# A change to a kernel

A Trainium2 kernel in raw Bass. Each change is traced through the code before it is run; then its result is given, and at the end why.

## The inputs

From the reference program:

~~~python
D_MODEL = 1024
BATCH = 1
SEQ = 512
DEPTH = 2
DEC_BATCH = 8
DEC_SEQ = 16
PAST_LEN = 1024
CHUNK = 64
N_MIXERS = 2
N_GLA_LAYERS = (DEPTH + 1) // 2
N_GDN_LAYERS = DEPTH // 2
DEEPNORM_ALPHA = (2.0 * DEPTH) ** 0.25
DEEPNORM_BETA = (8.0 * DEPTH) ** -0.25
LN_EPS = 1e-5
RMS_EPS = 1e-6
L2_EPS = 1e-6
FFN_RES = 0.5
GLA_HEADS = 4
GLA_DK = D_MODEL // 2 // GLA_HEADS
GLA_DV = D_MODEL // GLA_HEADS
GLA_GATE_RANK = 16
GLA_GATE_TAU = 16.0
GLA_QK_W = GLA_HEADS * GLA_DK
GLA_V_W = GLA_HEADS * GLA_DV
GLA_IN = 2 * GLA_QK_W + 2 * GLA_V_W
GDN_HEAD_DIM = 128
GDN_QK_HEADS = D_MODEL // GDN_HEAD_DIM
GDN_V_HEADS = 2 * GDN_QK_HEADS
GDN_KEY_W = GDN_QK_HEADS * GDN_HEAD_DIM
GDN_VAL_W = GDN_V_HEADS * GDN_HEAD_DIM
GDN_CONV = 4
GDN_CONV_DIM = 2 * GDN_KEY_W + GDN_VAL_W
GDN_IN = GDN_CONV_DIM + GDN_VAL_W + 2 * GDN_V_HEADS
D_FF = ((8 * D_MODEL // 3 + 127) // 128) * 128
kernel_name = 'hybrid_gla_gdn_macaron_stream_step'
~~~

The reference program's inputs, by name, type and shape:

~~~text
x_prompt: float32 [1, 512, 1024]
x_sample: float32 [8, 16, 1024]
state_gla: float32 [8, 1, 4, 128, 256]
state_gdn: float32 [8, 1, 16, 128, 128]
state_gdn_conv: float32 [8, 1, 3, 4096]
ln_g: float32 [2, 3, 1024]
ln_b: float32 [2, 3, 1024]
ffn1_w_gu: float32 [2, 1024, 5632]
ffn1_w_d: float32 [2, 2816, 1024]
ffn2_w_gu: float32 [2, 1024, 5632]
ffn2_w_d: float32 [2, 2816, 1024]
gla_w_in: float32 [1, 1024, 3072]
gla_w_a1: float32 [1, 1024, 16]
gla_w_a2: float32 [1, 16, 512]
gla_b_a: float32 [1, 512]
gla_norm_g: float32 [1, 256]
gla_w_o: float32 [1, 1024, 1024]
gdn_w_in: float32 [1, 1024, 6176]
gdn_conv_w: float32 [1, 4, 4096]
gdn_a_log: float32 [1, 16]
gdn_dt_bias: float32 [1, 16]
gdn_norm_g: float32 [1, 128]
gdn_w_o: float32 [1, 2048, 1024]
~~~

## The kernel

This version passes the check below. Parts that the changes do not touch are left out, as marked.

~~~python
from contextlib import ExitStack
import numpy as np
import concourse.bass as bass
from concourse import mybir
F32 = mybir.dt.float32
F32R = mybir.dt.float32r
U32 = mybir.dt.uint32
ALU = mybir.AluOpType
ACT = mybir.ActivationFunctionType
P = 128
D = 1024
KT = D // P
SEQ = 512
STREAMS, SLEN = 8, 16
TOK = SEQ + STREAMS * SLEN
TT = TOK // P
HALF = TOK // 2
PT = SEQ // P
# ... lines 19 to 21 left out
GROUPS = (8, 7, 7)
N_FFN = 2 * DEPTH
GLA_HEADS = 4
# ... lines 25 to 41 left out
CH_GLA = GLA_HEADS * 6 + KT
# ... lines 43 to 56 left out
def constants():
    t = np.arange(P)
    row, col = t[:, None], t[None, :]
    out = np.zeros((P, N_LOADED), np.float32)
    out[:, C_ID:C_ID + P] = row == col
    out[:, C_ONES:C_ONES + P] = 1.0
    for at, n in ((C_L128, P), (C_L64, GLA_CHUNK), (C_L16, SLEN)):
        out[:, at:at + P] = (row <= col) & (row // n == col // n)
    out[:, C_NEG128:C_NEG128 + P] = np.where(out[:, C_L128:C_L128 + P] > 0, 0.0, NEG)
    out[:, C_NEG16:C_NEG16 + P] = np.where(out[:, C_L16:C_L16 + P] > 0, 0.0, NEG)
    out[:, C_BO16:C_BO16 + P] = row // SLEN == col // SLEN
# ... lines 68 to 76 left out
    for r in range(2):
        out[:, C_PAR + r] = t // SLEN % 2 == r
        out[:, C_PCOL + r * P:C_PCOL + (r + 1) * P] = col // SLEN % 2 == r
    return out
def build(nc, wstream, x_in, consts, ln_cols, w_a1, w_a2, b_a, norm_cols, w_ab, a_dt, conv_w, hist_in,
          gla_s, gdn_s, y_out, gla_p_out, gdn_p_out, hist_out, gla_s_out, gdn_s_out):
    with ExitStack() as ctx:
        def sb(name, shape, dt=F32):
            return ctx.enter_context(nc.sbuf_tensor(name, shape, dt))
# ... lines 86 to 88 left out
        hh = sb("hh", [P, 8, TOK], F32R)
        hl = sb("hl", [P, 8, TOK], F32R)
        raw = sb("raw", [P, 2, D])
        wh = sb("wh", [P, 2, D], F32R)
        wl = sb("wl", [P, 2, D], F32R)
        cs = sb("cs", [P, N_CONST])
        lnc = sb("lnc", [P, DEPTH * 3, 2, KT])
        nrm = sb("nrm", [P, 4])
# ... lines 97 to 104 left out
        gem = ctx.enter_context(nc.psum_tensor("gem", [P, 2, 2, 512], F32))
# ... lines 106 to 114 left out
        def const(at, n=P):
# ... lines 116 to 121 left out
        class Signal:
            def __init__(self, name, per=1, by=1, before=0):
                self.sem = ctx.enter_context(nc.semaphore(name))
                self.per, self.by = per, by
                self.before = before
            def at(self, step, j=0):
                return (number(step) * self.per + (j + 1 + self.before)) * self.by
        class Tile:
            def __init__(self, b, per, i, j):
                self.n = i * per + (b + j)
                self.half = i * (per // 2) + (b + j) // 2
        def tile(b, per, i, j):
            return b + per * i + j if isinstance(i, int) else Tile(b, per, i, j)
        def number(T):
            return T.n if isinstance(T, Tile) else T
        def half(T):
            return T // 2 if isinstance(T, int) else T.half
        loaded = [Signal("chunk_loaded_even", by=16), Signal("chunk_loaded_odd", by=16)]
        hi_ready = Signal("chunk_hi_ready")
        lo_ready = Signal("chunk_lo_ready")
        tile_done = Signal("tile_done")
        evacuated = [Signal("even_tile_evacuated"), Signal("odd_tile_evacuated")]
# ... lines 144 to 146 left out
        base, first_tile = {}, 0
        for kind, occ in PLAN:
            base[kind, occ] = first_tile
# ... lines 150 to 152 left out
        def load_start(sp):
# ... lines 154 to 157 left out
            for dst, src in ((cs[:], consts[:, 0:N_CONST]), (neg_in, consts[:, N_CONST:N_LOADED]), (lnc[:], ln_cols),
                             (nrm[:], norm_cols)):
                sp.dma_start(dst, src).then_inc(inputs_loaded.sem, inputs_loaded.by)
        N_IN = 4
        def pe_tile(pe, T, par, kts, rh, rl, before=None):
            if not (isinstance(T, int) and T < 2):
                pe.wait_ge(evacuated[par].sem, evacuated[par].at(half(T) - 1))
            pe.wait_ge(lo_ready.sem, lo_ready.at(T))
            for k in range(kts):
                if before:
                    before(k)
                w_hi, w_lo = wh[:, par, k * P:(k + 1) * P], wl[:, par, k * P:(k + 1) * P]
                for n, (w, r) in enumerate(((w_hi, rh), (w_hi, rl), (w_lo, rh))):
                    for s in range(2):
                        mm = pe.matmul(gem[:, par, s, 0:HALF], w, r[:, k, s * HALF:(s + 1) * HALF],
                                       start=(k == 0 and n == 0), stop=(k == kts - 1 and n == 2))
            mm.then_inc(tile_done.sem, tile_done.by)
        def slot(par):
            return gem[:, par, :, 0:HALF]
        def halves(ap):
            return ap.rearrange("p (s n) -> p s n", s=2)
        def act_split(act, T, par):
            if isinstance(T, int) and T + 2 >= N_CHUNKS:
                return
            nxt = half(T) + 1
            act.wait_ge(loaded[par].sem, loaded[par].at(nxt))
            if not (isinstance(T, int) and T < 0):
                act.wait_ge(tile_done.sem, tile_done.at(T))
            act.copy(wh[:, par, :], raw[:, par, :]).then_inc(hi_ready.sem, hi_ready.by)
# ... lines 187 to 200 left out
        def in_line(n, body):
            for i in range(n):
                body(i)
        def sp_supply(sp):
            with sp.Fori(1, N_CHUNKS // 2) as i:
                for par in range(2):
                    T = tile(0, 2, i, par)
                    sp.wait_ge(lo_ready.sem, lo_ready.at(T) - 2)
                    sp.dma_start(raw[:, par, :], wstream[number(T)]).then_inc(loaded[par].sem, loaded[par].by)
        def pool_supply(pool, first, end):
            def body(i):
                for par in range(2):
                    T = tile(first, 2, i, par)
                    pool.wait_ge(hi_ready.sem, hi_ready.at(T))
                    pool.tensor_tensor(wl[:, par, :], raw[:, par, :], wh[:, par, :].bitcast(F32),
                                              ALU.subtract)\
                       .then_inc(lo_ready.sem, lo_ready.by)
# ... lines 218 to 223 left out
        def ffn_parts(occ):
            b, f0 = base["ffn", occ], 0
            for g, n in enumerate(GROUPS):
# ... lines 227 to 229 left out
        def pe_ffn(pe, occ):
            for g, n, f0, b_up, b_down in ffn_parts(occ):
                def up(i):
                    if g == 0 and isinstance(i, int) and i == 0:
                        return pe_first_pair(pe, "ffn", occ)
                    for par in range(2):
                        pe_tile(pe, tile(b_up, 2, i, par), par, KT, xh, xl)
                in_line(n, up)
                def down(i):
                    for par in range(2):
                        def need(k):
                            if k == 0:
                                pe.wait_ge(hid_lo.sem, hid_lo.at(f0 + n - 2))
                            if k == n - 1:
                                pe.wait_ge(hid_lo.sem, hid_lo.at(f0 + n - 1))
                        pe_tile(pe, tile(b_down, 2, i, par), par, n, hh, hl, before=need)
                in_line(KT // 2, down)
        def act_ffn(act, occ):
            for g, n, f0, b_up, b_down in ffn_parts(occ):
                def up(i):
                    T = tile(b_up, 2, i, 0)
                    act.wait_ge(tile_done.sem, tile_done.at(T))
                    act_split(act, T, 0)
                    if not (isinstance(T, int) and T < 2):
                        act.wait_ge(evacuated[1].sem, evacuated[1].at(half(T) - 1))
                    act.activation(halves(gate), slot(0), ACT.Silu).then_inc(evacuated[0].sem, evacuated[0].by)
                    act_split(act, tile(b_up, 2, i, 1), 1)
                loop(act, n, up, peel_first=(occ == 0 and g == 0))
                last = g == len(GROUPS) - 1
                def down(i):
                    for par in range(2):
                        T = tile(b_down, 2, i, par)
                        act_split(act, T, par)
                        if last:
                            act_square(act, ("ffn", occ), T, par, i)
                loop(act, KT // 2, down, peel_first=last, peel_last=(b_down + KT == N_CHUNKS))
        def dve_ffn(dve, occ):
            for g, n, f0, b_up, b_down in ffn_parts(occ):
                def up(i):
                    T = tile(b_up, 2, i, 1)
                    dve.wait_ge(evacuated[0].sem, evacuated[0].at(half(T)))
                    dve.wait_ge(tile_done.sem, tile_done.at(T))
                    if not (isinstance(i, int) and f0 + i < 1):
                        dve.wait_ge(hid_lo.sem, hid_lo.at(f0 + i - 1))
                    dve.tensor_tensor(halves(hid), halves(gate), slot(1), ALU.mult)\
                       .then_inc(evacuated[1].sem, 1)
                    dve.wait_ge(evacuated[1].sem, evacuated[1].at(half(T)))
                    dve.tensor_copy(hh[:, i, :], hid).then_inc(hid_hi.sem, 1)
                    dve.wait_ge(hid_hi.sem, hid_hi.at(f0 + i))
                    dve.tensor_tensor(hl[:, i, :], hid, hh[:, i, :].bitcast(F32), ALU.subtract)\
                       .then_inc(hid_lo.sem, 1)
                loop(dve, n, up, peel_first=(occ == 0 and g == 0))
                dve_down(dve, ("ffn", occ), b_down, 2.0 * ALPHA if g == 0 else 1.0,
# ... lines 283 to 285 left out
        def act_square(act, ph, T, par, i):
            k = i * 2 + (KT * LN_OF[ph] + par)
            act.wait_ge(evacuated[par].sem, evacuated[par].at(half(T)))
# ... lines 289 to 291 left out
        def dve_down(dve, ph, b_down, scale, stats):
            def body(i):
                for par in range(2):
                    T = tile(b_down, 2, i, par)
                    xt = x[:, i * 2 + par, :]
                    dve.wait_ge(tile_done.sem, tile_done.at(T))
                    dve.scalar_tensor_tensor(out=halves(xt), in0=halves(xt), scalar=scale, in1=slot(par),
                                             op0=ALU.mult, op1=ALU.add).then_inc(evacuated[par].sem, 1)
                    if not stats:
                        continue
                    k = i * 2 + (KT * LN_OF[ph] + par)
                    dve.wait_ge(evacuated[par].sem, evacuated[par].at(half(T)))
# ... lines 304 to 327 left out
        def pe_ln(pe, ph):
# ... lines 329 to 335 left out
            for j, (b, dg) in enumerate(((0, diag_r), (2, diag_n))):
                flat = dg.rearrange("p t n -> p (t n)")
                pe.wait_ge(diag_ready.sem, diag_ready.at(L, j))
                for s in range(2):
                    mm = pe.matmul(msc[:, b + s, 0:HALF], ones, flat[:, s * HALF:(s + 1) * HALF], start=True, stop=True)
# ... lines 341 to 353 left out
        def dve_ln(dve, ph):
# ... lines 355 to 379 left out
            for k in range(KT):
                dve.tensor_tensor(halves(norm_a[:, k % 2, :]), halves(x[:, k, :]), msc[:, 0:2, 0:HALF], ALU.mult)\
# ... lines 382 to 387 left out
                dve.tensor_tensor(halves(norm_b[:, k % 2, :]), halves(norm_a[:, k % 2, :]), msc[:, 2:4, 0:HALF],
# ... lines 389 to 395 left out
        def xsplit_wait(pe, kind, occ):
            prev = PLAN.index((kind, occ)) - 1
            def need(k, part):
                if prev < 0:
                    pe.wait_ge(start_split.sem, start_split.at(k, part))
                elif part == 0:
                    pe.wait_ge(xh_ready.sem, xh_ready.at(LN_OF[PLAN[prev]], k))
                else:
                    pe.wait_ge(xl_ready.sem, xl_ready.at(LN_OF[PLAN[prev]], k))
            return need
        start_split.per = 2
        flat = msc[:].rearrange("p b n -> p (b n)")
        pair = [flat[:, 0:TOK], flat[:, 2 * 512:2 * 512 + TOK]]
        def tiles5(ap):
            return ap.rearrange("p (t n) -> p t n", t=TT)
        def col(t, n=P):
            return slice(t * n, (t + 1) * n)
        def bc(ap, n):
            return ap.unsqueeze(2).broadcast_to([P, ap.shape[1], n])
        def transposes(pe, out, src, signal):
            for t in range(TT):
                mm = pe.transpose(out[:, col(t)], src[:, col(t)], ident)
            mm.then_inc(signal.sem, signal.by)
        def pe_tile_parts(pe, T, par, parts, need=None):
            if parts[0] == 0:
                if not (isinstance(T, int) and T < 2):
                    pe.wait_ge(evacuated[par].sem, evacuated[par].at(half(T) - 1))
                pe.wait_ge(lo_ready.sem, lo_ready.at(T))
            for k in parts:
                w_hi, w_lo = wh[:, par, col(k)], wl[:, par, col(k)]
                for n, (w, r) in enumerate(((w_hi, xh), (w_lo, xh), (w_hi, xl))):
                    if need and n != 1:
                        need(k, n // 2)
                    for s in range(2):
                        mm = pe.matmul(gem[:, par, s, 0:HALF], w, r[:, k, s * HALF:(s + 1) * HALF],
                                       start=(k == 0 and n == 0), stop=(k == KT - 1 and n == 2))
            if parts[-1] == KT - 1:
                mm.then_inc(tile_done.sem, tile_done.by)
        def by_column_groups(pe, w):
            for s in range(2):
                for r in range(2):
                    for j in range(NROW):
                        mm = pe.matmul(msc[ROWS * j:ROWS * (j + 1), s, 0:HALF], w[:, NROW * r + j, :],
                                       x[:, NROW * r + j, s * HALF:(s + 1) * HALF], start=r == 0, stop=r == 1,
                                       skip_group_check=True)
            return mm
        def pe_first_pair(pe, kind, occ):
            need, b = xsplit_wait(pe, kind, occ), base[kind, occ]
            for k in range(KT // 2):
                pe_tile_parts(pe, b, 0, [k], need)
# ... lines 446 to 461 stand in the diff
                    T = tile(b_down, 2, i, par)
                    act_split(act, T, par)
                    if stats:
                        act_square(act, ph, T, par, i)
            loop(act, KT // 2, down, peel_first=stats, peel_last=(b_down + KT == N_CHUNKS))
        a_in = [view(j * TOK, TOK) for j in range(4)]
        a_z = [view((4 + j) * TOK, TOK) for j in range(2)]
# ... lines 469 to 487 left out
        gla = {n: Signal("gla_" + n, per=p) for n, p in dict(
            rank_mm=1, rank=1, logit_mm=TT, logit_act=3 * TT, la=TT, zeroed=1,
            lah=1, bc_mm=1, bs=1, v_mm=2, v=2, exp=2, kdiff=1, kexp=1, dec=3, ke_mm=1, ke=1, att_mm=1, att=1,
            s_zero=1, u_mm=NCK, o_mm=NCK, state=NCK, o=TT, qm=1, vx=1, su_mm=1, s_dec=1, s_new=2,
            sq=1, ss=1, std=1, rs=1, on=1, og_mm=2, og=2, split=2, mid=1).items()}
# ... lines 493 to 497 left out
        def gla_tile(i, j):
            return tile(base["gla", 0] + 4, 6, i, GLA_ORDER.index(j))
        def pe_gla(pe, occ):
            b = base["gla", 0]
            L = LN_OF["ffn", 0]
            def first(j):
                pe_tile_parts(pe, b + j, j % 2, range(KT))
# ... lines 505 to 510 left out
            for t in range(TT):
# ... lines 512 to 514 left out
                pe.matmul(bank, a_rank[:, col(t)], a_w2, start=True, stop=False)
                pe.matmul(bank, ones[0:1, :], a_b[0:1, :], start=False, stop=True).then_inc(gla["logit_mm"].sem, gla["logit_mm"].by)
                if t:
                    pe_tile_parts(pe, b + 2, 0, range(2 * t - 2, 2 * t))
            first(3)
            def body(i, last=False):
                h = i
                def parts(a, b):
                    for n in range(a, b):
# ... lines 524 to 529 stand in the diff
                    mm = pe.matmul(flat[:, col(t)], a_lah[:, t, :], const(C_L64 if t < PT else C_L16),
                                   start=True, stop=True)
                mm.then_inc(gla["bc_mm"].sem, gla["bc_mm"].by)
                parts(7, 9)
                pe.wait_ge(evacuated[0].sem, evacuated[0].at(half(v_tile(i, 2))))
                transposes(pe, pair[1], a_in[2], gla["v_mm"])
                pe.wait_ge(gla["bs"].sem, gla["bs"].at(h))
                pe.wait_ge(evacuated[1].sem, evacuated[1].at(half(v_tile(i, 3))))
                transposes(pe, pair[0], a_in[3], gla["v_mm"])
                parts(9, 14)
                pe.wait_ge(gla["dec"].sem, gla["dec"].at(h, 2))
                pe.wait_ge(gla["v"].sem, gla["v"].at(h, 1))
                transposes(pe, pair[0], a_kd, gla["ke_mm"])
                for t in range(TT):
                    mm = pe.matmul(pair[1][:, col(t)], a_ki[:, col(t)], a_qd[:, col(t)], start=True, stop=True)
                mm.then_inc(gla["att_mm"].sem, gla["att_mm"].by)
                parts(14, 16)
                pe.wait_ge(gla["ke"].sem, gla["ke"].at(h))
                pe.wait_ge(gla["att"].sem, gla["att"].at(h))
                for n in range(NCK):
# ... lines 550 to 568 left out
                    if n < 7:
                        parts(16 + 3 * n, 19 + 3 * n)
                parts(37, 40)
# ... lines 572 to 583 left out
                parts(40, 43)
# ... lines 585 to 589 left out
                                   a_vx[two, :, :].rearrange("p r n -> p (r n)"), start=True, stop=True)
                mm.then_inc(gla["su_mm"].sem, gla["su_mm"].by)
                parts(43, 48)
                pe.wait_ge(gla["on"].sem, gla["on"].at(h))
                pe.wait_ge(gla["s_new"].sem, gla["s_new"].at(h, 1))
                for d in range(2):
                    for t in range(TT):
                        mm = pe.transpose(pair[d][:, col(t)], a_o[:, t, d * P:(d + 1) * P], ident)
# ... lines 598 to 604 stand in the diff
            with eng.Fori(0, GLA_HEADS - 1) as i:
                body(i)
            body(GLA_HEADS - 1, last=True)
        def act_gla(act, occ):
            b = base["gla", 0]
            def copy_in(T, par, j):
                act.wait_ge(tile_done.sem, tile_done.at(T))
                act.copy(halves(a_in[j]), slot(par)).then_inc(evacuated[par].sem, evacuated[par].by)
# ... lines 613 to 615 left out
            act.copy(halves(a_rank), msc[:, 0:2, 0:HALF])\
# ... lines 617 to 630 left out
            def body(i, last=False):
                h = i
                def tile_out(n):
                    j, par = GLA_ORDER[n], n % 2
                    if last and j < 4:
                        return
                    T = gla_tile(i, j)
                    act.wait_ge(tile_done.sem, tile_done.at(T))
                    if j >= 4:
                        act.activation(halves(a_z[j - 4]), slot(par), ACT.Silu).then_inc(evacuated[par].sem, evacuated[par].by)
                    else:
                        act.copy(halves(a_in[j]), slot(par)).then_inc(evacuated[par].sem, evacuated[par].by)
                    act_split(act, T, par)
                act.dma_start(a_sin.rearrange("p s d n -> p s (d n)"), gla_s[h]).then_inc(a_sld.sem, a_sld.by)
                act.wait_ge(gla["v_mm"].sem, gla["v_mm"].at(h, 0))
                act.copy(a_vt[:, :, 0:P], tiles5(pair[1])).then_inc(gla["v"].sem, gla["v"].by)
                act.wait_ge(gla["v_mm"].sem, gla["v_mm"].at(h, 1))
                act.copy(a_vt[:, :, P:2 * P], tiles5(pair[0])).then_inc(gla["v"].sem, gla["v"].by)
# ... lines 649 to 653 left out
                tile_out(0)
                act.wait_ge(gla["ke_mm"].sem, gla["ke_mm"].at(h))
                act.copy(a_ket, tiles5(pair[0])).then_inc(gla["ke"].sem, gla["ke"].by)
                tile_out(1)
                for n in range(NCK):
# ... lines 659 to 661 left out
                    if n in (2, 5):
                        tile_out(2 if n == 2 else 3)
                tile_out(4)
# ... lines 665 to 674 left out
                tile_out(5)
# ... lines 676 to 680 left out
            act_projection(act, ("gla", 0), b + GLA_HEADS * 6, stats=True)
        def dve_gla(dve, occ):
            b = base["gla", 0]
# ... lines 684 to 689 left out
            def body(i, last=False):
# ... lines 691 to 694 left out
                dve.tensor_copy(a_bs, pair[0]).then_inc(gla["bs"].sem, gla["bs"].by)
# ... lines 696 to 706 left out
                dve.wait_ge(evacuated[1].sem, evacuated[1].at(half(v_tile(i, 1))))
# ... lines 708 to 717 left out
                dve.copy_predicated(a_att[:, 0:PT, :], over_tiles(const(C_L64), PT).bitcast(U32),
                                    tiles5(pair[1])[:, 0:PT, :])
                dve.copy_predicated(a_att[:, PT, :], const(C_L16).bitcast(U32), pair[1][:, SEQ:TOK])\
                   .then_inc(gla["att"].sem, gla["att"].by)
# ... lines 722 to 756 left out
                for d in range(2):
                    dve.wait_ge(gla["og_mm"].sem, gla["og_mm"].at(h, d))
                    dve.wait_ge(evacuated[d].sem, evacuated[d].at(half(gla_tile(i, 4 + d))))
                    if d:
                        dve.wait_ge(gla["split"].sem, gla["split"].at(h, 0))
                    dve.scalar_tensor_tensor(out=a_og, in0=pair[d], scalar=nrm[:, d:d + 1], in1=a_z[d],
# ... lines 763 to 766 left out
            dve_down(dve, ("gla", 0), b + GLA_HEADS * 6, ALPHA, stats=True)
        split_hi = Signal("mixed_hi_ready")
        def split_hidden(dve, src, slot_pair, d, step, S):
            to = slot_pair * 2 + d
            k = step * 2 + (d + (0 if S is gla else 2 * GLA_HEADS))
            dve.wait_ge(S["og"].sem, S["og"].at(step, d))
            dve.tensor_copy(hh[:, to, :], src).then_inc(split_hi.sem, 1)
            dve.wait_ge(split_hi.sem, k + 1)
            dve.tensor_tensor(hl[:, to, :], src, hh[:, to, :].bitcast(F32), ALU.subtract)\
               .then_inc(S["split"].sem, S["split"].by)
        NU = 2 * TT
        d_in = [view(j * TOK, TOK) for j in range(4)]
        d_xp, d_acc = view(4 * TOK, XPW), view(4 * TOK + XPW, XPW)
        AT = 4 * TOK + 2 * XPW
        d_qk = view(AT + TOK, TOK)
        d_qt = view(AT, TT, P)
        d_z = [view(AT, TOK), d_qk]
# ... lines 784 to 792 left out
        d_og = [view(AT - NU * P, TOK), view(AT - NU * P + TOK, TOK)]
# ... lines 794 to 832 left out
        gdn = {n: Signal("gdn_" + n, per=p) for n, p in dict(
            ab_part=1, ab=1, ab_mm=1, gates=7, gact=5, cum_mm=1, cact=3, copied=1, zero=1, cum=1, neg=1, conv_h=1,
            hq=1, qk_mm=2, sq=NU, ss=1, std=1, rs=2, qt=1, kt=1, v_mm=2, v=2, kq_mm=2, kq=2, kk_mm=1, kk=2, qkm_mm=1,
            qkm=1, dt_mm=2, dt=2, att=2, m=2, ml=2, p_mm=12, p=12, y_mm=12, t=10, u=14, ex=2, cleared=2,
            s_zero=1, ks_mm=PT, km=1, f_mm=1, w=TT, a=TT, ke=TT, tw_mm=TT, vn=TT, o_mm=TT, o=TT, su_mm=PT, state=PT,
            vx=1, ssu_mm=1, s_dec=2, s_new=2, osq=NU, oss=1, ostd=1, ors=1, on=1, og_mm=2, og=2, split=2).items()}
        d_param = Signal("gdn_params_loaded", by=16)
        d_sld = Signal("gdn_state_loaded", by=16)
        d_sst = Signal("gdn_state_stored", per=2, by=16, before=1)
        gdn["og"].before = 2
        conv_step = Signal("conv_step", per=4)
# ... lines 844 to 850 stand in the diff
        QUADS = [slice(ROWS * q, ROWS * (q + 1)) for q in range(NROW)]
        def gdn_start(s_half):
            return base["gdn", 0] + 4 + s_half * (4 * 6 + KT)
        def gdn_tile(hf, i, n, last):
            return tile(gdn_start(hf), 6, i, n - 4 if last else n)
        def unit(v, t):
            return TT * v + t
        def units(v, n=TT):
# ... lines 859 to 865 left out
        def bank4(v, j, q, at=0, n=ROWS):
            return msc[q, 2 * v + j, at:at + PT * n].rearrange("p (t n) -> p t n", t=PT)
        def pe_gdn(pe, occ):
            b = base["gdn", 0]
            L = LN_OF[PLAN[PLAN.index(("gdn", 0)) - 1]]
            def first(j):
                pe_tile_parts(pe, b + j, j % 2, range(KT))
# ... lines 873 to 878 left out
            pe_tile_parts(pe, b + 2, 0, range(0, 2))
            pe.wait_ge(gdn["ab"].sem, gdn["ab"].at(0))
            for t in range(TT):
                mm = pe.matmul(msc[:, 2, col(t, ROWS)], d_ab[:, col(t)], const(C_EYE, ROWS), start=True, stop=True)
            mm.then_inc(gdn["ab_mm"].sem, gdn["ab_mm"].by)
            pe_tile_parts(pe, b + 2, 0, range(2, KT))
# ... lines 885 to 891 left out
            for s in range(STREAMS):
                mm = pe.matmul(msc[:, 3, s * 16:(s + 1) * 16],
                               cs[:, C_M8 + s:C_M8 + s + 1].broadcast_to([P, P]), d_gq[:, 0, PT, :],
                               start=True, stop=True)
            mm.then_inc(gdn["cum_mm"].sem, gdn["cum_mm"].by)
            first(3)
            pe.wait_ge(gdn["neg"].sem, gdn["neg"].at(0))
            pe.wait_ge(gdn["cact"].sem, gdn["cact"].at(0, 2))
# ... lines 900 to 908 stand in the diff
                transposes(pe, pair[0], d_in[0], gdn["qk_mm"])
                pe.wait_ge(gdn["og"].sem, gdn["og"].at(s - 1, 1))
                pe.wait_ge(conv_act.sem, conv_act.at(s * 4 + 1))
                transposes(pe, pair[1], d_in[1], gdn["qk_mm"])
                parts(1, 8)
                for j, free in ((0, gdn["qt"]), (1, gdn["kt"])):
                    pe.wait_ge(conv_act.sem, conv_act.at(s * 4 + 2 + j))
                    pe.wait_ge(free.sem, free.at(s))
                    transposes(pe, pair[j], d_in[2 + j], gdn["v_mm"])
                parts(8, 9)
                pe.wait_ge(gdn["v"].sem, gdn["v"].at(s, 0))
                transposes(pe, pair[0], d_qt.rearrange("p t n -> p (t n)"), gdn["kq_mm"])
                pe.wait_ge(gdn["v"].sem, gdn["v"].at(s, 1))
                transposes(pe, pair[1], d_kt.rearrange("p t n -> p (t n)"), gdn["kq_mm"])
                parts(9, 11)
                pe.wait_ge(gdn["kq"].sem, gdn["kq"].at(s, 1))
                for out, j, signal in ((0, 0, gdn["kk_mm"]), (1, 1, gdn["qkm_mm"])):
                    for t in range(TT):
                        mm = pe.matmul(pair[out][:, col(t)], d_kq[:, 0, col(t)], d_kq[:, j, col(t)],
                                       start=True, stop=True)
                    mm.then_inc(signal.sem, signal.by)
                parts(11, 12)
                pe.wait_ge(gdn["hq"].sem, gdn["hq"].at(s))
                for v, free, j in ((0, gdn["kk"], 1), (1, gdn["qkm"], 0)):
                    pe.wait_ge(free.sem, free.at(s, j))
                    pe.matmul(tiles5(pair[v])[:, 0:PT, :], ident_r, over_tiles(neg_r[0], PT),
                              start=True, stop=False, skip_group_check=True)
                    pe.matmul(pair[v][:, SEQ:TOK], ident_r, neg_r[1], start=True, stop=False, skip_group_check=True)
                    for t in range(TT):
                        mm = pe.matmul(pair[v][:, col(t)], num("g", t, v).broadcast_to([P, P]),
# ... lines 939 to 941 left out
                parts(12, 16)
                parts(16, 18)
                def small_p(lv, v):
                    pe.wait_ge(gdn["t"].sem, gdn["t"].at(s, after(lv - 1, v)))
                    for t in range(TT):
                        for q in QUADS:
                            mm = pe.matmul(msc[q, 2 * v, col(t, ROWS)], d_M[q, unit(v, t), q], c_T[q, v, t, :],
                                           start=True, stop=True)
                    mm.then_inc(gdn["p_mm"].sem, gdn["p_mm"].by)
                def small_y(lv, v):
                    pe.wait_ge(gdn["p"].sem, gdn["p"].at(s, product(lv, v)))
                    for t in range(TT):
                        for q in QUADS:
                            mm = pe.matmul(msc[q, 2 * v + 1, col(t, ROWS)], c_P[q, v, t, :], c_U[q, v, t, :],
                                           start=True, stop=True)
                    mm.then_inc(gdn["y_mm"].sem, gdn["y_mm"].by)
                def middle_p(lv, v):
                    pe.wait_ge(gdn["t"].sem, gdn["t"].at(s, after(lv - 1, v)))
                    for t in range(PT):
                        for lo, hi in ((0, 1), (2, 3)):
                            mm = pe.matmul(msc[QUADS[hi], 2 * v, col(t, ROWS)], d_M[QUADS[lo], unit(v, t), QUADS[hi]],
                                           c_T[QUADS[lo], v, t, :], start=True, stop=True)
                    mm.then_inc(gdn["p_mm"].sem, gdn["p_mm"].by)
                def middle_y(lv, v):
                    pe.wait_ge(gdn["p"].sem, gdn["p"].at(s, product(lv, v)))
                    for t in range(PT):
                        for lo, hi in ((0, 1), (2, 3)):
                            pe.matmul(msc[QUADS[lo], 2 * v + 1, col(t, ROWS)], c_P5[QUADS[hi], v, t, :],
                                      c_U[QUADS[hi], v, t, :], start=True, stop=True)
                        mm = pe.matmul(msc[QUADS[1], 2 * v + 1, col(PT + t, ROWS)], c_U[QUADS[1], v, t, :],
# ... lines 972 to 974 left out
                def large_p(lv, v):
                    pe.wait_ge(gdn["ex"].sem, gdn["ex"].at(s, v))
                    pe.wait_ge(gdn["u"].sem, gdn["u"].at(s, after(lv - 1, v)))
                    for t in range(PT):
                        mm = pe.matmul(msc[upper, 2 * v, col(t, 2 * ROWS)], d_M[lower, unit(v, t), upper],
                                       t64[lower, v, t, :], start=True, stop=True)
                    mm.then_inc(gdn["p_mm"].sem, gdn["p_mm"].by)
                def large_y(lv, v):
                    pe.wait_ge(gdn["p"].sem, gdn["p"].at(s, product(lv, v)))
                    for t in range(PT):
                        mm = pe.matmul(msc[lower, 2 * v + 1, col(t, 2 * ROWS)], c_P6[upper, v, t, :],
                                       d_U[upper, unit(v, t), upper], start=True, stop=True)
                    mm.then_inc(gdn["y_mm"].sem, gdn["y_mm"].by)
                for lv in range(1, LEVELS):
# ... lines 989 to 993 left out
                    parts(a, b)
                    second_of(lv, 0)
                    second_of(lv, 1)
                    parts(b, c)
                ks, qs, tw, o = (msc[:, j, 0:2 * P] for j in range(4))
                for t in range(PT):
# ... lines 1000 to 1005 left out
                    pe.matmul(ks, d_kq[:, 0, col(t)], both, start=True, stop=True)
                    pe.matmul(qs, d_kq[:, 1, col(t)], both, start=True, stop=True)\
# ... lines 1008 to 1020 left out
                    parts(a, b)
                    pe.wait_ge(gdn["w"].sem, gdn["w"].at(s, t))
                    for v in range(2):
                        mm = pe.matmul(tw[:, col(v)], d_U[:, unit(v, t), :], d_w[:, v, :], start=True, stop=True)
                    mm.then_inc(gdn["tw_mm"].sem, gdn["tw_mm"].by)
                    parts(b, c)
                    pe.wait_ge(gdn["vn"].sem, gdn["vn"].at(s, t))
                    pe.wait_ge(gdn["att"].sem, gdn["att"].at(s, 1))
                    if t == PT - 1:
                        pe.wait_ge(gdn["w"].sem, gdn["w"].at(s, PT))
                    for v in range(2):
                        mm = pe.matmul(o[:, col(v)], d_at[:, unit(v, t), :], d_vn[:, v, :], start=True, stop=True)
                    mm.then_inc(gdn["o_mm"].sem, gdn["o_mm"].by)
                    pe.wait_ge(gdn["ke"].sem, gdn["ke"].at(s, t))
                    for v in range(2):
                        mm = pe.matmul(ks[:, col(v)], d_ke[:, v, :], d_vn[:, v, :], start=True, stop=True)
                    mm.then_inc(gdn["su_mm"].sem, gdn["su_mm"].by)
                    parts(c, d)
                pe.wait_ge(gdn["a"].sem, gdn["a"].at(s, PT))
                for v in range(2):
                    mm = pe.matmul(tw[:, col(v)], d_U[:, unit(v, PT), :], d_ws[:, v, :], start=True, stop=True)
                mm.then_inc(gdn["tw_mm"].sem, gdn["tw_mm"].by)
                parts(40, 41)
                pe.wait_ge(gdn["vn"].sem, gdn["vn"].at(s, PT))
                pe.wait_ge(gdn["o"].sem, gdn["o"].at(s, PT - 1))
                for v in range(2):
                    mm = pe.matmul(o[:, col(v)], d_at[:, unit(v, PT), :], d_vn[:, v, :], start=True, stop=True)
                mm.then_inc(gdn["o_mm"].sem, gdn["o_mm"].by)
                parts(41, 43)
# ... lines 1050 to 1057 left out
                                       d_vx[two, v, :, :].rearrange("p r n -> p (r n)"), start=True, stop=True)
                mm.then_inc(gdn["ssu_mm"].sem, gdn["ssu_mm"].by)
                parts(43, 48)
                pe.wait_ge(gdn["on"].sem, gdn["on"].at(s))
                pe.wait_ge(gdn["s_new"].sem, gdn["s_new"].at(s, 1))
                for v in range(2):
                    for t in range(TT):
                        mm = pe.transpose(pair[v][:, col(t)], d_o[:, t, v, :], ident)
# ... lines 1066 to 1072 stand in the diff
            for i in range(GDN_KH // 2):
                body(hf, i, last=hf == 1 and i == GDN_KH // 2 - 1)
        def act_gdn(act, occ):
            b = base["gdn", 0]
            def conv_in(T, par, tilenum, first):
                act.wait_ge(tile_done.sem, tile_done.at(T))
                if not first:
                    act.wait_ge(conv_done.sem, conv_done.at(tilenum - 1))
                act.copy(d_xp[:, HIST:HIST + HALF], gem[:, par, 0, 0:HALF])
                act.copy(d_xp[:, HIST + HALF:XS0], gem[:, par, 1, 0:SEQ - HALF])
                act.copy(d_xp[:, XS0:XPW].rearrange("p (s n) -> p s n", s=STREAMS)[:, :, HIST:],
                                gem[:, par, 1, SEQ - HALF:HALF].rearrange("p (s n) -> p s n", s=STREAMS))\
                   .then_inc(evacuated[par].sem, evacuated[par].by)
                act_split(act, T, par)
            def conv_out(j, tilenum, freed=None):
# ... lines 1088 to 1090 left out
                act.activation(d_in[j][:, 0:SEQ], d_acc[:, 0:SEQ], ACT.Silu)
                act.activation(d_in[j][:, SEQ:TOK].rearrange("p (s n) -> p s n", s=STREAMS),
                                      d_acc[:, XS0:XPW].rearrange("p (s n) -> p s n", s=STREAMS)[:, :, 0:SLEN],
                                      ACT.Silu)\
# ... lines 1095 to 1117 left out
            def body(hf, i, last=False):
                s = i + 4 * hf
                def conv_end(j):
                    if not last:
                        freed = (gdn["qk_mm"], s, j) if j < 2 else (gdn["v_mm"], s, j - 2)
                        conv_out(j, s * 4 + (4 + j), freed)
                def tile_out(j):
                    T = gdn_tile(hf, i, j, last)
                    if j < 4:
                        if not last:
# ... lines 1128 to 1135 stand in the diff
                    for t in range(TT):
                        k = j * TT + t
                        if k:
                            act.wait_ge(gdn["sq"].sem, gdn["sq"].at(s, k - 1))
                        ins = act.activation(d_sqs, pair[j][:, col(t)], ACT.Square, accum_out=d_ss[:, k:k + 1])
                        ins.then_inc(gdn["sq"].sem, gdn["sq"].by)
                act.wait_ge(gdn["ss"].sem, gdn["ss"].at(s))
                act.activation(d_rs, d_ss, ACT.Sqrt).then_inc(gdn["std"].sem, gdn["std"].by)
                tile_out(0)
                for j in range(2):
                    act.wait_ge(gdn["v_mm"].sem, gdn["v_mm"].at(s, j))
                    act.copy(d_vt[:, j], tiles5(pair[j])).then_inc(gdn["v"].sem, gdn["v"].by)
                for j in range(2):
                    act.wait_ge(gdn["kq_mm"].sem, gdn["kq_mm"].at(s, j))
                    act.copy(d_kq[:, 1 - j, :], pair[j]).then_inc(gdn["kq"].sem, gdn["kq"].by)
                act.wait_ge(gdn["qkm_mm"].sem, gdn["qkm_mm"].at(s))
                act.copy(d_qk, pair[1]).then_inc(gdn["qkm"].sem, gdn["qkm"].by)
                for v in range(2):
                    act.wait_ge(gdn["dt_mm"].sem, gdn["dt_mm"].at(s, v))
                    for t in range(TT):
# ... lines 1156 to 1165 stand in the diff
                        act.copy(t64[q, v, :, q], c_T[q, v, 0:PT, :])
                    for q in QUADS:
                        ins = act.copy(d_U[q, units(v), q], c_U[q, v, :, :])
                    ins.then_inc(gdn["ex"].sem, gdn["ex"].by)
                conv_end(2)
                act.wait_ge(gdn["y_mm"].sem, gdn["y_mm"].at(s, product(LEVELS - 1, 1)))
                act.dma_start(d_sin, gdn_s[s]).then_inc(d_sld.sem, d_sld.by)
                tile_out(3)
# ... lines 1174 to 1181 left out
                def from_state(t):
                    ready = gdn["ks_mm"].at(s, t) if t < PT else gdn["f_mm"].at(s)
                    act.wait_ge(gdn["ks_mm" if t < PT else "f_mm"].sem, ready)
                    for v in range(2):
                        src = msc[:, 1, col(v)] if t < PT else msc[:, 2, col(2 + v)]
                        ins = act.activation(d_o[:, t, v, :], src, ACT.Copy, scale=num("eg", t, v))
                    ins.then_inc(gdn["a"].sem, gdn["a"].by)
                def new_values(t):
                    act.wait_ge(gdn["tw_mm"].sem, gdn["tw_mm"].at(s, t))
                    for v in range(2):
                        ins = act.activation(d_vn[:, v, :], msc[:, 2, col(v)], ACT.Copy, scale=num("beta", t, v))
                    ins.then_inc(gdn["vn"].sem, gdn["vn"].by)
                act.wait_ge(gdn["att"].sem, gdn["att"].at(s, 1))
# ... lines 1195 to 1197 left out
                    if t:
                        squares(t - 1)
                    if t == 2:
                        conv_end(3)
                from_state(PT)
                new_values(PT)
                squares(3)
# ... lines 1205 to 1212 stand in the diff
            for hf in range(2):
                gdn_in_line(hf, body)
                act_projection(act, ("gdn", 0), proj_start(hf), stats=hf == 1)
        def dve_gdn(dve, occ):
            b = base["gdn", 0]
            def conv(T, par, tilenum, head, j, first=False, taps=range(CONV)):
                if 0 in taps and not first:
# ... lines 1220 to 1222 left out
                if 0 in taps:
                    dve.tensor_copy(seg[:, :, 0:HIST], old).then_inc(gdn["conv_h"].sem, gdn["conv_h"].by)
                    dve.wait_ge(gdn["conv_h"].sem, gdn["conv_h"].at(tilenum))
                    dve.wait_ge(evacuated[par].sem, evacuated[par].at(half(T)))
# ... lines 1227 to 1247 left out
            dve.tensor_copy(halves(d_ab), msc[:, 0:2, 0:HALF]).then_inc(gdn["ab"].sem, gdn["ab"].by)
# ... lines 1249 to 1284 left out
            def body(hf, i, last=False):
                s = i + 4 * hf
                def convolve(j, taps=range(CONV)):
                    if not last:
                        conv(gdn_tile(hf, i, j, last), j % 2, s * 4 + (4 + j), s + 1, j, taps=taps)
# ... lines 1290 to 1301 left out
                dve.tensor_tensor(d_qt, tiles5(pair[0]), bc(d_rs[:, 0:TT], P), ALU.mult).then_inc(gdn["qt"].sem, gdn["qt"].by)
                dve.tensor_tensor(d_kt, tiles5(pair[1]), bc(d_rs[:, TT:NU], P), ALU.mult).then_inc(gdn["kt"].sem, gdn["kt"].by)
# ... lines 1304 to 1307 left out
                for v in range(2):
                    dve.tensor_tensor(d_M[:, units(v), :], tiles5(pair[0]), bc(d_hq[:, 1, :, v], P), ALU.mult)\
# ... lines 1310 to 1332 left out
                def attention(v):
                    dve.tensor_tensor(d_at[:, units(v), :], d_dt[:, units(v), :], qk5, ALU.mult)\
                       .then_inc(gdn["att"].sem, gdn["att"].by)
# ... lines 1336 to 1388 left out
                def less_old(t):
                    ready = gdn["ks_mm"].at(s, t) if t < PT else gdn["f_mm"].at(s)
                    dve.wait_ge(gdn["ks_mm" if t < PT else "f_mm"].sem, ready)
                    for v in range(2):
                        out, src = (d_w, msc[:, 0, col(v)]) if t < PT else (d_ws, msc[:, 3, col(2 + v)])
# ... lines 1394 to 1409 left out
                                                ALU.mult)
                    ins.then_inc(gdn["vx"].sem, gdn["vx"].by)
                def new_stream(v):
                    dve.wait_ge(gdn["ssu_mm"].sem, gdn["ssu_mm"].at(s))
                    dve.wait_ge(gdn["s_dec"].sem, gdn["s_dec"].at(s, v))
                    pairs = d_sin[:, v].rearrange("p (j r) n -> p j (r n)", r=2)
                    dve.tensor_tensor(pairs, pairs, msc[:, :, 2 * P * v:2 * P * (v + 1)], ALU.add)\
                       .then_inc(gdn["s_new"].sem, gdn["s_new"].by)
# ... lines 1418 to 1424 stand in the diff
                for t in range(PT):
                    key_ends(t)
                    less_old(t)
                    if t == 0:
                        convolve(3, range(0, 2))
                    if t == 1:
                        convolve(3, range(2, CONV))
# ... lines 1432 to 1441 left out
                    for v in range(2):
                        ins = dve.scalar_tensor_tensor(out=d_s[:, v, :], in0=d_s[:, v, :],
                                                       scalar=num("egl", t, v), in1=msc[:, 0, col(v)],
# ... lines 1445 to 1462 left out
            for hf in range(2):
                gdn_in_line(hf, body)
                dve_down(dve, ("gdn", 0), proj_start(hf), ALPHA if hf == 0 else 1.0, stats=hf == 1)
# ... lines 1466 to 1490 left out
        def _(pool):
            done = 0
            for n, ph in enumerate(PLAN):
                end = base[PLAN[n + 1]] + 2 if ph != PLAN[-1] else N_CHUNKS
# ... lines 1495 to 1531 left out
def lay_weights(ins):
    out = np.zeros((N_CHUNKS, P, D), np.float32)
    n = 0
    def put(w, row, col, rows=D):
        nonlocal n
        out[n] = chunk(w[row:row + rows, col:col + P])
# ... lines 1538 to 1543 left out
    for kind, occ in PLAN:
# ... lines 1545 to 1554 left out
        elif kind == "gla":
            w, wo = ins["gla_w_in"][0], ins["gla_w_o"][0]
            qkv = [(h * P, 512 + h * P, 1024 + 2 * h * P, 1024 + (2 * h + 1) * P) for h in range(GLA_HEADS)]
            put_head(w, qkv[0], ())
            for h in range(GLA_HEADS):
                put_head(w, (2048 + 2 * h * P, 2048 + (2 * h + 1) * P), qkv[h + 1] if h + 1 < GLA_HEADS else ())
# ... lines 1561 to 1623 left out
~~~

## The check

Each version is built for the chip and then run in the instruction-level simulator with its race detector on. The run must end, and the outputs must be finite and agree with the reference within bounds. A version can fail by a data race, a semaphore race, a deadlock, NaN or inf, wrong values, a read of memory that it has not written, or a refusal by the build. The simulator fills memory that was never written with NaN and refuses most reads of bytes that still belong to an earlier tile. The race detector takes semaphore waits and drains, with what follows from them, as order. Queue order serves between TensorE's matmuls and transposes, except in the row-tile case below; on another engine it does not order a compute instruction's write after an earlier compute instruction's read, whatever the distance. It also counts as data races, when nothing orders them, two engines on one PSUM bank and 32-partition quadrant, reads included; two matmuls from different row tiles of one tiling mode into one bank and quadrant; and two Pool instructions in which different Q7 cores both read or both write the same 16 partitions, the cores being counted from each operand's start partition. A wait on an engine's compute instruction covers its earlier compute instructions. Most reads of SBUF or PSUM bytes last written under another tensor's name are refused, padding included.

## Change 1, to the kernel above

~~~diff
--- before.py
+++ after.py
@@ -446,16 +446,28 @@
                 pe_tile_parts(pe, b + 1, 1, [k])
             pe_tile_parts(pe, b, 0, range(KT // 2, KT), need)
             pe_tile_parts(pe, b + 1, 1, range(KT // 2, KT))
-        def pe_projection(pe, b_down, ready, last_step):
-            def down(i):
-                for par in range(2):
-                    def need(k):
-                        if k == 0:
-                            pe.wait_ge(ready.sem, ready.at(last_step - 1, 1))
-                        if k == KT - 2:
-                            pe.wait_ge(ready.sem, ready.at(last_step, 1))
-                    pe_tile(pe, tile(b_down, 2, i, par), par, KT, hh, hl, before=need)
-            in_line(KT // 2, down)
+        def pe_projection_part(pe, b_down, m, k, ready, last_step):
+            T, par = b_down + m, m % 2
+            if k == 0:
+                pe.wait_ge(evacuated[par].sem, evacuated[par].at(half(T) - 1))
+                pe.wait_ge(lo_ready.sem, lo_ready.at(T))
+                pe.wait_ge(ready.sem, ready.at(last_step - 1, 1))
+            if k == KT - 2:
+                pe.wait_ge(ready.sem, ready.at(last_step, 1))
+            w_hi, w_lo = wh[:, par, col(k)], wl[:, par, col(k)]
+            for n, (w, r) in enumerate(((w_hi, hh), (w_hi, hl), (w_lo, hh))):
+                for s in range(2):
+                    mm = pe.matmul(gem[:, par, s, 0:HALF], w, r[:, k, s * HALF:(s + 1) * HALF],
+                                   start=(k == 0 and n == 0), stop=(k == KT - 1 and n == 2))
+            if k == KT - 1:
+                mm.then_inc(tile_done.sem, tile_done.by)
+        def early_parts(n, slots):
+            parts = [(m, k) for m in range(2) for k in range(KT - 2)]
+            return [parts[p] for p in range(len(parts)) if slots[0] + p * (slots[1] - slots[0]) // len(parts) == n]
+        def pe_projection(pe, b_down, ready, last_step, begun):
+            for m in range(KT):
+                for k in range(KT - 2 if begun and m < 2 else 0, KT):
+                    pe_projection_part(pe, b_down, m, k, ready, last_step)
         def act_projection(act, ph, b_down, stats):
             def down(i):
                 for par in range(2):
@@ -524,6 +536,9 @@
                         j = GLA_ORDER[n // KT]
                         if not (last and j < 4):
                             pe_tile_parts(pe, gla_tile(i, j), n // KT % 2, [n % KT])
+                            continue
+                        for m, k in early_parts(n, (2 * KT, 6 * KT)):
+                            pe_projection_part(pe, base["gla", 0] + 4 + GLA_HEADS * 6, m, k, gla["split"], h)
                 parts(0, 7)
                 pe.wait_ge(gla["lah"].sem, gla["lah"].at(h))
                 for t in range(TT):
@@ -598,7 +613,7 @@
                     mm.then_inc(gla["og_mm"].sem, gla["og_mm"].by)
             in_line(GLA_HEADS - 1, body)
             body(GLA_HEADS - 1, last=True)
-            pe_projection(pe, b + GLA_HEADS * 6, gla["split"], GLA_HEADS - 1)
+            pe_projection(pe, b + GLA_HEADS * 6, gla["split"], GLA_HEADS - 1, True)
         def v_tile(i, j):
             return tile(base["gla", 0], 6, i, j)
         def gla_loop(eng, body):
@@ -844,7 +859,7 @@
         conv_done = Signal("conv_done")
         conv_act = Signal("conv_silu_done")
         hist_stored = Signal("hist_stored", by=16)
-        Z_PARTS = 4 * KT
+        LAST_Z = 28
         LEVEL_PARTS = {1: (18, 19, 21), 2: (21, 22, 24), 3: (24, 25, 26), 4: (26, 27, 28), 5: (28, 29, 30),
                        6: (30, 31, 32)}
         SEQ_PARTS = ((32, 33, 34, 35), (35, 35, 36, 37), (37, 37, 38, 39), (39, 39, 40, 40))
@@ -900,9 +915,16 @@
             def body(hf, i, last=False):
                 s = i + 4 * hf
                 def parts(a, b):
-                    for n in range(Z_PARTS if last else 0, 6 * KT):
-                        if a <= n < b:
+                    for n in range(a, b):
+                        if not last:
                             pe_tile_parts(pe, gdn_tile(hf, i, n // KT, last), n // KT % 2, [n % KT])
+                            continue
+                        for p in range(2 * KT):
+                            if p * LAST_Z // (2 * KT) == n:
+                                j = 4 + p // KT
+                                pe_tile_parts(pe, gdn_tile(hf, i, j, last), j % 2, [p % KT])
+                        for m, k in early_parts(n, (LAST_Z, 6 * KT)):
+                            pe_projection_part(pe, proj_start(hf), m, k, gdn["split"], s)
                 parts(0, 1)
                 pe.wait_ge(gdn["og"].sem, gdn["og"].at(s - 1, 0))
                 pe.wait_ge(conv_act.sem, conv_act.at(s * 4))
@@ -1066,7 +1088,7 @@
                     mm.then_inc(gdn["og_mm"].sem, gdn["og_mm"].by)
             for hf in range(2):
                 gdn_in_line(hf, body)
-                pe_projection(pe, proj_start(hf), gdn["split"], 4 * hf + 3)
+                pe_projection(pe, proj_start(hf), gdn["split"], 4 * hf + 3, hf == 1)
         def proj_start(hf):
             return base["gdn", 0] + (4 + 4 * 6 if hf == 0 else CH_GDN - KT)
         def gdn_in_line(hf, body):
@@ -1128,8 +1150,9 @@
                             conv_in(T, j % 2, s * 4 + (4 + j), False)
                         return
                     act.wait_ge(tile_done.sem, tile_done.at(T))
-                    act.wait_ge(gdn["att"].sem, gdn["att"].at(s, 1))
-                    act.activation(halves(d_z[j - 4]), slot(j % 2), ACT.Silu).then_inc(evacuated[j % 2].sem, evacuated[j % 2].by)
+                    if not last:
+                        act.wait_ge(gdn["att"].sem, gdn["att"].at(s, 1))
+                    act.activation(halves(d_in[j - 4] if last else d_z[j - 4]), slot(j % 2), ACT.Silu).then_inc(evacuated[j % 2].sem, evacuated[j % 2].by)
                     act_split(act, T, j % 2)
                 for j in range(2):
                     act.wait_ge(gdn["qk_mm"].sem, gdn["qk_mm"].at(s, j))
@@ -1156,10 +1179,10 @@
                         ins = act.activation(d_dt[:, unit(v, t), :], pair[v][:, col(t)], ACT.Exp,
                                              bias=num("ngc", t, v))
                     ins.then_inc(gdn["dt"].sem, gdn["dt"].by)
-                tile_out(1)
+                tile_out(4 if last else 1)
                 conv_end(0)
                 conv_end(1)
-                tile_out(2)
+                tile_out(5 if last else 2)
                 for v in range(2):
                     act.wait_ge(gdn["t"].sem, gdn["t"].at(s, after(SMALL - 1, v)))
                     for q in QUADS[0:2]:
@@ -1205,8 +1228,9 @@
                 squares(4)
                 act.wait_ge(gdn["oss"].sem, gdn["oss"].at(s))
                 act.activation(d_ors, d_os, ACT.Sqrt).then_inc(gdn["ostd"].sem, gdn["ostd"].by)
-                tile_out(4)
-                tile_out(5)
+                if not last:
+                    tile_out(4)
+                    tile_out(5)
                 act.wait_ge(gdn["s_new"].sem, gdn["s_new"].at(s, 1))
                 act.dma_start(gdn_s_out[s], d_sin).then_inc(d_sst.sem, d_sst.by)
                 act.dma_start(gdn_p_out[s], d_s).then_inc(d_sst.sem, d_sst.by)
@@ -1418,7 +1442,8 @@
                 def gate_outputs(v):
                     dve.wait_ge(gdn["og_mm"].sem, gdn["og_mm"].at(s, v))
                     dve.wait_ge(evacuated[v].sem, evacuated[v].at(half(gdn_tile(hf, i, 4 + v, last))))
-                    dve.scalar_tensor_tensor(out=d_og[v], in0=pair[v], scalar=nrm[:, 2:3], in1=d_z[v],
+                    dve.scalar_tensor_tensor(out=d_og[v], in0=pair[v], scalar=nrm[:, 2:3],
+                                             in1=d_in[v] if last else d_z[v],
                                              op0=ALU.mult, op1=ALU.mult)\
                        .then_inc(gdn["og"].sem, gdn["og"].by)
                     split_hidden(dve, d_og[v], i, v, s, gdn)
~~~

### Trace

**Step 1: inventory, in diff order.**
- Hunk 1: `pe_projection` is rebuilt from `pe_projection_part(pe, b_down, m, k, ready, last_step)`. It touches `gem[:, par]`, `wh`/`wl`, `hh`/`hl`, and the `evacuated`, `lo_ready`, split and `tile_done` semaphores. `early_parts` spreads 12 pairs (m in 0..1, k in 0..5) over slots.
- Hunk 2: in the last GLA head, `parts` issues early projection parts with tile base `base["gla", 0] + 4 + GLA_HEADS * 6`.
- Hunk 3: the GLA projection is called with `begun=True`.
- Hunk 4: `Z_PARTS` is replaced by `LAST_Z = 28`.
- Hunk 5: the last GDN step spreads two z tiles over slots 0..27 and early projection parts over 28..47.
- Hunk 6: the GDN projection has `begun` only for hf == 1.
- Hunks 7 to 9: in the last GDN step ACT evacuates the z tiles earlier, into `d_in[0]` and `d_in[1]`, without the `att` wait.
- Hunk 10: `gate_outputs` reads `d_in[v]` in the last step.

**Step 2: does the rebuilt projection keep the old instruction stream when `begun` is false?**
For m = 0..7 and k = 0..7, T is `b_down + m` and par is `m % 2`. The former `tile(b_down, 2, i, par)` gave `b_down + 2*i + par`, the same numbers. At k = 0 it waits on evacuation, then `lo_ready`, then `ready.at(last_step - 1, 1)`. At k = 6 it waits on `ready.at(last_step, 1)`. The three products and both halves s keep their order, and the increment on `tile_done` comes at k = 7. The old exemption for T < 2 is absent, but every projection tile is far above 2. The rewrite is equivalent.

**Step 3: are all twelve early parts issued in the last GLA head?**
The slots are 16 + p*32//12, that is 16, 18, 21, 24, 26, 29, 32, 34, 37, 40, 42, 45. The printed calls cover 0..7, 7..9, 9..14, 14..16, then 16+3n..19+3n for n = 0..6 (to 37), then 37..40, 40..43 and 43..48. Each slot is visited once. For the last head, slots with a j of 4 or 5 go to the `pe_tile_parts` branch and `continue`. With projection starting straight after two z tiles, those are the first two positions, slots 0..15, so slots 16..47 reach the new loop. All twelve are issued, and `begun` then resumes at k = 6.

**Step 4: are the hidden rows ready?**
Early k is 0..5. `split_hidden` writes `to = slot_pair * 2 + d`, so k = 0..5 belongs to heads 0..2. The wait is `gla["split"].at(h - 1, 1)` with h = 3, which is head 2's second split. The data order is sound so far.

**Step 5: is the tile number the same as the projection's?**
The early call passes `base["gla", 0] + 4 + GLA_HEADS * 6`, which is base + 28. The later call passes `b + GLA_HEADS * 6`, with `b = base["gla", 0]`, which is base + 24. `act_projection` and `dve_down` also use `b + GLA_HEADS * 6`.

Which is right? `CH_GLA = GLA_HEADS * 6 + KT` is 32 chunks, so the eight projection chunks are base + 24..31. The last head's tiles from `gla_tile(3, j)` are base + 4 + 18 + 0 and + 1, which are base + 22 and base + 23. Base + 24 follows directly. The early parts therefore name projection tile 4 rather than tile 0.

**Step 6: what does that wrong number do?**
The data addresses depend on m and par only, so it affects the waits. FFN 0 has 2*(8+7+7) + 3*8 = 68 tiles, so with it first in PLAN the GLA base is 68 and T = 68 + 28 = 96.

At slot 16, m = 0 and k = 0, PE executes `pe.wait_ge(evacuated[par].sem, evacuated[par].at(half(T) - 1))`. `at(47)` is 48. The even tiles up to number 90 (base + 22) give only 46 evacuations. The missing two are tiles 92 and 94, the projection's own tiles m = 0 and m = 2.

Those evacuations come from `dve_down`, which first waits `tile_done.at(92)`, a count of 93. PE increments `tile_done` for tile 92 only at m = 0, k = 7, later in PE's own program. Only 92 tiles, 0..91, can be done at slot 16.

The next wait is no easier: `lo_ready.at(96)` needs chunk 96 split. `act_split` writes that only after `tile_done.at(94)`. Both waits lie behind the PE instruction that is blocked.

**Step 7: could another increment release PE?**
The printed even evacuations are one per even tile: ACT for copied or gated tiles, DVE for down tiles. Each follows its own `tile_done` wait. In the GLA region, `tile_out` returns for j < 4 in the last head, so it adds nothing. ACT and DVE continue the last head only until they need `u_mm`, `o_mm`, `su_mm` or `og_mm` products that PE issues after the slot. No printed path supplies counts 47 and 48, and the cycle closes on every schedule.

**Step 8: GDN number, for contrast.**
There the early call passes `proj_start(hf)`, and hf is 1 for the last body, giving base + CH_GDN - KT. `pe_projection` uses the same expression, so this mistake is absent.

**Step 9: GDN slots.**
The z parts fall at p*28//16: the first z tile ends at slot 12 and the second at slot 26. Early parts fall at 28 + p*20//12, last at 46. The final calls run through 43..48. ACT's `tile_out(4)` follows the `dt` exponentials, and its slot 12 is in `parts(12, 16)`, which needs no later ACT result. `tile_out(5)` needs slot 26, inside level 4 of `LEVEL_PARTS`; the large level that needs `ex` comes later. No cycle shows in the printed lines.

**Step 10: the `d_in` reuse.**
In the last step `conv_end` writes nothing, so `d_in[0]` and `d_in[1]` have no new convolution output. Their last PE readers are the `qk_mm` transposes, and ACT waits `gdn["qk_mm"].at(s, j)` for both j before `tile_out(4)`. The DVE reader waits on `evacuated[v]`. Whether `d_in` overlaps another live view rests on omitted lines. Execution does not get that far anyway.

**Step 11: weighing.**
Operands are legal matmuls on existing buffers, and the closures resolve before they are called. The tile offset of + 4 in the last GLA head is met first and is certain: PE waits for evacuations of projection tiles that it has yet to compute. The forecast is a stop with every engine waiting, before any GDN change is reached.

Verdict before the run: it deadlocks (chance of passing: 3 in 100).

### Result

The version deadlocked.

~~~text
DeadlockException: Deadlock detected!
simulate(): machine quiescent with 13 timeline(s) still parked — deadlock:
  Core 0: ACT waits for PE, PE waits for ACT.
  The program has branches, so an instruction said to be still to come may never run.
  Core 0: ACT is stuck at I-760 (TensorCopy, kernel.py:676): gla_o_mm (Sem147) is 25 and must be >= 26. PE I-11980 (Matmult, kernel.py:581) would add 1, but comes 14 instructions after I-11965, where PE is stuck; 6 more instructions would add to it.
  Core 0: PE is stuck at I-11965 (EventSemaphore, just before kernel.py:460): even_tile_evacuated (Sem105) is 46 and must be >= 48. ACT I-904 (Activation, kernel.py:255) would add 1, but comes 68 instructions after I-760, where ACT is stuck; 49 more instructions would add to it.
  Core 0: SP is stuck at I-30530 (Fuse
~~~

## Trying a fix

Steps 5 and 6 found it: PE stands at `even_tile_evacuated` 46 of 48, the count for tile 96 instead of 92. ACT's `gla_o_mm` 25 of 26 lies behind PE. The message is cut at SP. The early call must name the later projection's tile base.

~~~diff
--- before.py
+++ after.py
@@ -539,5 +539,5 @@
                             continue
                         for m, k in early_parts(n, (2 * KT, 6 * KT)):
-                            pe_projection_part(pe, base["gla", 0] + 4 + GLA_HEADS * 6, m, k, gla["split"], h)
+                            pe_projection_part(pe, base["gla", 0] + GLA_HEADS * 6, m, k, gla["split"], h)
                 parts(0, 7)
                 pe.wait_ge(gla["lah"].sem, gla["lah"].at(h))
~~~

For tile 92 the wait becomes 46, which the message shows already reached, and chunk 92 is split after tile 90. Tile 93 likewise follows tile 91. `parts` rebinds `b`, so `base["gla", 0]` stays spelled out. The GDN part now runs for the first time: its tile numbers agree, and slots 12 and 26 precede the large level that needs `ex`. The remaining risk is `d_in` sharing bytes with a view in left-out lines. Chance of passing: 88 in 100.

The patched version passed the check.

The pass shows that the stop is gone once the early GLA parts carry the projection's own tile numbers, and that the GDN part, which the first run never reached, passes with them; no run tested that part alone, and it was not run on a chip. The patch cures the fault and gives up nothing: all early parts stay. The other early call already agrees with its projection through `proj_start(hf)`, so no printed place remains to mend. The forecast's placing of the large level rests on left-out lines.

## Why change 1 failed

The deciding rule comes from the code: a wait must be met by increments that do not themselves lie behind it. The debugging page of the Trainium skill lists unsatisfiable semaphore waits as a cause of hangs, so a chip would hang too (not run).

Before the change, PE took its projection tile numbers from one call, `b + GLA_HEADS * 6`, the expression that `act_projection` and `dve_down` also receive.

The trace in hindsight. Steps 5 and 6 decided it, and their numbers recount. Step 7 named `o_mm` among the products that ACT would lack, which the message confirms.

One wording in step 6 is false: for `lo_ready.at(96)` it says "`act_split` writes that". In the printed lines `act_split` writes only `wh` and increments `hi_ready`; Pool's subtraction writes `wl` and increments `lo_ready`. The block remains, since Pool waits for `hi_ready`. Step 6 also says that the data addresses depend on m and par only; they depend on k too, but not on T, so its conclusion about the waits stands.

Steps 3 and 4 rested on the unprinted `GLA_ORDER` and split call, step 6 on `PLAN`, step 9 on the unprinted level dispatch. The patched version's pass settles in the simulator step 9's doubt about a cycle and step 10's about `d_in` overlap.

To carry over. When tiles are issued early from a second call site, compute the tile number at both sites and compare the semaphore count it demands with the increments possible before that instruction; an operand address that ignores the number will not reveal the error.
